# A change to a kernel

A Trainium2 kernel in raw Bass. Each change is traced through the code before it is run; then its result is given, and at the end why.

## The inputs

From the reference program:

~~~python
D_MODEL = 1024
BATCH = 1
SEQ = 512
DEPTH = 1
DEC_BATCH = 8
DEC_SEQ = 8
PAST_LEN = 2048
PAGE_SIZE = 128
M_HEADS = 4
M_HEAD_DIM = 128
M_WIDTH = M_HEADS * M_HEAD_DIM
M_CHUNK = 64
CONV_WIDTH = 4
QK_WIDTH = 2 * M_WIDTH
A_HEADS = 4
A_HEAD_DIM = 128
A_GROUP_WIDTH = A_HEADS * A_HEAD_DIM
WINDOWS = (128, 512, 2048)
DILATIONS = (1, 4, 16)
N_GROUPS = 3
A_OUT_WIDTH = A_GROUP_WIDTH
IN_SPLITS = (QK_WIDTH, M_WIDTH, M_WIDTH, M_HEADS, M_HEADS) + (A_GROUP_WIDTH,) * (3 * N_GROUPS) + (D_MODEL, D_MODEL)
D_IN = sum(IN_SPLITS)
P_HEADS = 8
P_QDIM = 256
P_HALF = P_QDIM // 2
P_NKEYS = 128
P_EXPERTS = P_NKEYS * P_NKEYS
P_TOPK = 16
P_TOKEN_BLOCK = 256
RMS_EPS = 1e-6
kernel_name = 'hybrid_mlstm_dilated_attn_peer_step'
~~~

The reference program's inputs, by name, type and shape:

~~~text
x_prompt: float32 [1, 512, 1024]
x_sample: float32 [8, 8, 1024]
cache_win0_kv: float32 [1, 8, 128, 2, 4, 128]
cache_win1_kv: float32 [1, 8, 512, 2, 4, 128]
cache_win2_kv: float32 [1, 8, 2048, 2, 4, 128]
state_mlstm_C: float32 [1, 8, 4, 128, 128]
state_mlstm_n: float32 [1, 8, 4, 128]
state_mlstm_m: float32 [1, 8, 4]
state_conv: float32 [1, 8, 3, 1024]
c_prompt: float32 [1, 1024]
c_sample: float32 [8, 1024]
w_ada: float32 [1, 1024, 6144]
b_ada: float32 [1, 6144]
g_pre1: float32 [1, 1024]
g_post1: float32 [1, 1024]
g_pre2: float32 [1, 1024]
g_post2: float32 [1, 1024]
w_in: float32 [1, 1024, 8712]
conv_w: float32 [1, 4, 1024]
conv_b: float32 [1, 1024]
b_igate: float32 [1, 4]
b_fgate: float32 [1, 4]
mh_norm_g: float32 [1, 512]
w_a: float32 [1, 512, 1024]
w_b: float32 [1, 512, 1024]
w_out: float32 [1, 1024, 1024]
peer_wq: float32 [1, 1024, 2048]
peer_k1: float32 [1, 128, 128]
peer_k2: float32 [1, 128, 128]
peer_u: float32 [1, 16384, 1024]
peer_v: float32 [1, 16384, 1024]
~~~

## The kernel

This version passes the check below. Parts that the changes do not touch are left out, as marked.

~~~python
from contextlib import ExitStack
import numpy as np
import concourse.bass as bass
from concourse import mybir
F32 = mybir.dt.float32
U32 = mybir.dt.uint32
ALU = mybir.AluOpType
ACT = mybir.ActivationFunctionType
AX = mybir.AxisListType.X
P = 128
D = 1024
KD = D // P
SEQ = 512
PT = SEQ // P
NS, LS = 8, 8
TS = NS * LS
T = SEQ + TS
TH = T // 2
H = 4
G = 3
WINDOWS = (128, 512, 2048)
DILATIONS = (1, 4, 16)
RES = (1, 4, 8)
# ... lines 24 to 27 left out
SLOTS = PH * TOPK
# ... lines 29 to 32 left out
CHUNK = 512
# ... lines 34 to 43 left out
HALF = SEQ // 2
# ... lines 45 to 52 left out
def key_cols(i):
    parity, half = parity_of(i)
    near, own = (2 + half) * P, (1 + half) * P
    return [(0, half * P, near, 0), (1, parity * HALF, own, near), (2, parity * HALF, own, near + own)]
NKMAX = max(sum(n for _, _, n, _ in key_cols(i)) for i in range(PT))
def constants():
# ... lines 59 to 64 left out
    row = np.arange(P)
    smask = np.zeros((P, 2, G * (P + TS)), np.float32)
    for q in range(2):
        own = q * 4 + (row // LS) % 4
        at = row % LS
        for g in range(G):
# ... lines 71 to 73 left out
            new = (own[:, None] == seq[None, :]) & (dist >= 0) & (dist % DILATIONS[g] == 0)
# ... lines 75 to 80 left out
    carry[0:SEQ:P] = 0.0
    carry[SEQ::LS] = 0.0
    restart = np.zeros(T)
    restart[SEQ::LS] = NEG
# ... lines 85 to 104 left out
def placed(nc, name, shape, offset):
    return nc.alloc_sbuf_tensor_at(name, shape, F32, offset=offset)
# ... lines 107 to 119 left out
        self.eng, self.sem, self.n = eng, sem, 0
# ... lines 121 to 124 left out
class FirstInput:
    FIRST = 3
    STAT, ROOT, PIECE, FOLD = 0, 2, 6, 7
    QUARTER = T // 4
    PAIRS = KD // 2
    def __init__(self, nc, k, d, ctx, at_pieces, at_small):
        self.k, self.d = k, d
        sb = lambda n, s: ctx.enter_context(nc.sbuf_tensor(n, s, F32))
        self.w = placed(nc, "ada_w", [P, KD, KD, 2 * P], at_pieces)
        self.part = placed(nc, "ada_part", [P, 2, 2 * P], at_small)
        self.mean = placed(nc, "ada_mean", [P, T], at_small + 2048)
        self.ones = placed(nc, "ada_ones", [P, 32], at_small + 2048 + 4 * T)
        self.pick = placed(nc, "ada_pick", [P, 4, P], at_small + 2048 + 4 * T + 128)
        self.rt, self.rs = (placed(nc, name, [P, self.QUARTER], at_small + 4224 + 4 * T + 4 * self.QUARTER * n)
                            for n, name in enumerate(("ada_rt", "ada_rs")))
# ... lines 140 to 144 left out
        self.ready = [k.sem(f"ada_w_ready{c}") for c in range(KD)]
# ... lines 146 to 153 left out
    def load(self, sp, w):
        d, half = self.d, KD // 2
        sp.dma_start(self.cT[:], d["cT"]).then_inc(self.s_c, 16)
        for n in range(2):
            cs = slice(n * half, (n + 1) * half)
            sp.dma_start(self.k.hT[:, cs, :], d["xT"][:, cs, :]).then_inc(self.s_x[n], 16)
        for c in range(KD):
            sp.dma_start(self.w[:, c], d["w_ada_in"][c]).then_inc(self.ready[c], 16)
            if c % 2:
                sp.dma_start(w[:, c - 1:c + 1, :], d["w_attn_qk"][0][:, c - 1:c + 1, :]).then_inc(self.qk_ready[c // 2], 16)
    def constants(self, act):
        k, d = self.k, self.d
        for dst, src in ((self.fold9, "c_fold9"), (self.bcol, "b_ada"), (self.gcol, "g_pre1")):
            act.dma_start(dst[:], d[src]).then_inc(self.s_const, 16)
        for dst, src in ((k.ident, "c_ident"), (k.sel, "c_sel"), (k.block, "c_block"), (k.fold, "c_fold"), (k.iota, "c_iota")):
            act.dma_start(dst[:], d[src]).then_inc(k.s_const, 16)
# ... lines 170 to 177 left out
    def sums(self, pe):
        Q = self.QUARTER
        pe.wait_ge(self.s_ones, 2)
        for at, (c, done) in enumerate(((0, self.s_sqa), (2, self.s_sqd), (4, self.s_sqa), (6, self.s_sqd))):
            pe.wait_ge(done, at // 2 + 1)
# ... lines 183 to 194 left out
    def piece(self, pe, c):
        pe.wait_ge(self.ready[c], 16)
# ... lines 197 to 225 left out
    def prompt(self, act, c):
# ... lines 227 to 229 left out
        act.activation(k.hT[:, c, 0:SEQ], k.hT[:, c, 0:SEQ], ACT.Identity, scale=k.scale1[:, c, 0:1],
# ... lines 231 to 234 left out
    def modulation(self, dve, c):
        k = self.k
        dve.wait_ge(self.s_fold, c + 1)
        src = self.k.ps[:, self.FOLD, :]
        dve.tensor_scalar(k.shift1[:, c, :], src[:, 0:NC], self.bcol[:, 0, c:c + 1], None, ALU.add)
        dve.tensor_scalar(k.scale1[:, c, :], src[:, NC:2 * NC], self.bcol[:, 1, c:c + 1], self.gcol[:, c:c + 1], ALU.add,
                          ALU.mult).then_inc(self.s_scale, 1)
    def sample(self, dve, chain, c):
        k = self.k
        x = k.hT[:, c, SEQ:T].rearrange("p (s l) -> p s l", s=NS)
# ... lines 245 to 248 left out
class LateModulation:
    CHUNKS = 4 * D // CHUNK
    SLOTS = 1
    BANK = 7
    def __init__(self, nc, k, d, ctx):
        sb = lambda n, s: ctx.enter_context(nc.sbuf_tensor(n, s, F32, side="right"))
        self.k, self.d = k, d
        self.ring = sb("late_ring", [P, self.SLOTS, KD, CHUNK])
        self.bias, self.gain = sb("late_bias", [P, D]), sb("late_gain", [P, D])
        self.rows = sb("late_rows", [P, D])
        self.ready = [k.sem(f"late_w_ready{r}") for r in range(self.SLOTS)]
        self.s_mm, self.s_in, self.s_taken, self.s_rows, self.s_out = (
            k.sem("late_" + n) for n in ("mm", "in", "taken", "rows", "out"))
    def load(self, sp, chunks):
        for w in chunks:
            if w >= self.SLOTS:
                sp.wait_ge(self.s_mm, w - self.SLOTS + 1)
            sp.dma_start(self.ring[:, w % self.SLOTS], self.d["w_ada"][w]).then_inc(
                self.ready[w % self.SLOTS], 16)
# ... lines 268 to 270 left out
    def product(self, pe, w):
        pe.wait_ge(self.ready[w % self.SLOTS], 16 * (w // self.SLOTS + 1))
        if w >= 4:
            pe.wait_ge(self.s_taken, w // 4)
        for c in range(KD):
            for j in range(4):
                mm = pe.matmul(self.k.ps[32 * j:32 * j + 32, self.BANK, (w % 4) * P:(w % 4 + 1) * P], self.k.cs[:, c, :],
                               self.ring[:, w % self.SLOTS, c, j * P:(j + 1) * P], start=c == 0, stop=c == KD - 1)
# ... lines 279 to 287 left out
        if half == 0:
            dve.tensor_tensor(rows[:, o:mid], rows[:, o:mid], gain[:, o:mid], ALU.mult).then_inc(self.s_rows, 1)
        else:
            dve.scalar_tensor_tensor(rows[:, o:mid], rows[:, o:mid], 1.0, gain[:, o:mid], ALU.add,
                                     ALU.mult).then_inc(self.s_rows, 1)
            dve.tensor_tensor(rows[:, mid:], rows[:, mid:], gain[:, mid:], ALU.mult).then_inc(self.s_rows, 1)
    def store(self, sp):
        sp.wait_ge(self.s_rows, 3)
        for j in range(4):
            dst = self.d["rows"].rearrange("n a (w j x) -> n (a w) j x", w=2, j=4)[:, :, j, :]
            sp.dma_start(dst, self.rows[32 * j:32 * j + NC, :].rearrange("n (w x) -> n w x", x=P)).then_inc(self.s_out, 16)
        sp.wait_ge(self.s_out, 64)
        rows = self.d["rows"].rearrange("n j x -> n (j x)")
        sp.dma_start(self.d["rows_of"][0:P], rows[0].partition_broadcast(P)).then_inc(self.s_out, 16)
        for s in range(NS):
            at = P + s * LS
            sp.dma_start(self.d["rows_of"][at:at + LS], rows[1 + s].partition_broadcast(LS)).then_inc(self.s_out, 16)
def weight_ring(nc, k, name, ctx, slots, side=None):
    ring = Shared()
    ring.w = ctx.enter_context(nc.sbuf_tensor(name + "_ring", [P, slots, KD, CHUNK], F32, side=side))
    ring.ready = [k.sem(f"{name}_w_ready{r}") for r in range(slots)]
    ring.slots, ring.loaded = slots, 0
    return ring
def attention_projections(nc, k, d, a, held, late, first):
# ... lines 312 to 318 stand in the diff
            else:
                row = row.rearrange("p (c q) -> p c q", c=2)
                act.activation(row[:, :, 0:TH // 2], by_parity(halves[0]), ACT.Copy)
                act.activation(row[:, :, TH // 2:HALF], by_parity(halves[1][:, 0:SEQ - TH]), ACT.Copy)
            return act.activation(k.qkS[:, H * n + j, :], halves[1][:, SEQ - TH:], ACT.Copy)
        jobs.append(("feature", d["w_attn_qk"][n], take))
    for g in range(G):
        def take(act, j, r, res, g=g):
            return act.activation(a.v[:, j, g, :], res, ACT.Copy)
        jobs.append(("token", d["w_attn_v"][g], take))
    units = []
    for n, (kind, _, _) in enumerate(jobs):
        units += [(n, j) for j in range(CHUNK // P if kind == "feature" else NCH)]
    last_unit = {}
    for u, (n, _) in enumerate(units):
        last_unit[n] = u
    folded = [u for u, (n, j) in enumerate(units) if jobs[n][0] == "token" and j == PT]
    ps, hT = k.ps, k.hT
    def banks(u):
        return (4, 5) if u == 2 else (u % 2, 2 + u % 2)
    wring, ready, slots = held.w, held.ready, held.slots
    s_mm, s_ev, s_half, s_whole = (k.sem(f"ap_{n}") for n in ("mm", "taken", "half", "whole"))
    with nc.Block() as block:
        @block.gpsimd
        def _(pool):
            first.fill(pool)
            for u in range(len(units) - 3):
                pool.wait_ge(s_mm, u + 1)
                for _ in range(1 + u % 2):
                    dst, src = k.rolls.pop()
                    pool.dma_start(dst, src).then_inc(k.s_roll, 16)
        @block.sync
        def _(sp):
            first.load(sp, wring[:, 0])
            for n in range(1, slots):
                sp.dma_start(wring[:, n], jobs[n][1]).then_inc(ready[n], 16)
            a.masks.load(sp)
            late.load(sp, range(1))
            late.load_rows(sp)
            for n in range(slots, len(jobs)):
                sp.wait_ge(s_mm, last_unit[n - slots] + 1)
                late.load(sp, range(n - slots + 1, n - slots + 2))
                sp.dma_start(wring[:, n % slots], jobs[n][1]).then_inc(ready[n % slots], 16)
# ... lines 362 to 368 stand in the diff
                sp.wait_ge(s_ev, last_unit[2 * G + g] + 1)
                sp.dma_start(d["v_p"][g], a.v[:, :, g, :]).then_inc(a.s_kv, 16)
        @block.tensor
        def _(pe):
            def feature(u, j, w, c):
                on = dict(start=c == 0, stop=c == KD - 1)
                left, right = banks(u)
                pe.matmul(ps[:, left, 0:TH], w[:, c, j * P:(j + 1) * P], hT[:, c, 0:TH], **on)
                return pe.matmul(ps[:, right, 0:TH], w[:, c, j * P:(j + 1) * P], hT[:, c, TH:T], **on)
            first.sums(pe)
            pe.wait_ge(first.s_cs, 1)
            pe.wait_ge(first.s_silu, 1)
            first.piece(pe, 0)
            first.spread(pe)
            pe.wait_ge(first.s_const, 48)
            first.folded(pe, 0)
            for c in range(KD):
                if c + 1 < KD:
                    first.piece(pe, c + 1)
                pe.wait_ge(first.qk_ready[c // 2], 16)
                pe.wait_ge(first.s_prompt, c + 1)
                pe.wait_ge(first.s_sample, c + 1)
                for u in range(first.FIRST):
                    mm = feature(u, u, wring[:, 0], c)
# ... lines 393 to 396 left out
            for u in range(first.FIRST, len(units)):
                n, j = units[u]
                if j == 0:
                    pe.wait_ge(ready[n % slots], 16 * (n // slots + (n % slots > 0)))
# ... lines 401 to 422 left out
        def _(dve):
# ... lines 424 to 445 left out
            for f, u in enumerate(folded):
# ... lines 447 to 455 left out
        def _(act):
# ... lines 457 to 474 left out
            for u, (n, j) in enumerate(units):
# ... lines 476 to 488 left out
class Masks:
    def __init__(self, nc, k, d, ctx):
        self.d = d
        self.tile = ctx.enter_context(nc.sbuf_tensor("pa_masks", [P, 2 * NATIVE + 2 * HALF], F32))
        self.loaded = k.sem("pa_masks")
    def load(self, sp):
        sp.dma_start(self.tile[:], self.d["c_masks"]).then_inc(self.loaded, 16)
# ... lines 496 to 498 left out
class MlstmProjections:
    SLOTS = 2
    BANK = 6
    WIDE = CHUNK // 2
    def __init__(self, nc, k, d, m, ctx):
        self.k, self.m = k, m
        self.ring = ctx.enter_context(nc.sbuf_tensor("mp_ring", [P, self.SLOTS, KD, self.WIDE], F32))
        self.ready = [k.sem(f"mp_w_ready{r}") for r in range(self.SLOTS)]
# ... lines 507 to 510 left out
        for load in range(self.loads):
            self.pieces += [(load, j) for j in range(4 if load < 4 else NCH)]
            self.last.append(len(self.pieces))
        self.done_pe = self.done_act = 0
    def load(self, sp, loads):
        for n in loads:
            if n >= self.SLOTS:
                sp.wait_ge(self.s_mm, self.last[n - self.SLOTS])
            sp.dma_start(self.ring[:, n % self.SLOTS], self.weights[n]).then_inc(self.ready[n % self.SLOTS], 16)
    def product(self, pe, count):
        for u in range(self.done_pe, self.done_pe + count):
            n, j = self.pieces[u]
            if j == 0:
                pe.wait_ge(self.ready[n % self.SLOTS], 16 * (n // self.SLOTS + 1))
            if u >= 2:
                pe.wait_ge(self.s_taken, u - 1)
            w, hT, bank = self.ring[:, n % self.SLOTS], self.k.hT, self.BANK + u % 2
# ... lines 528 to 530 left out
                    mm = pe.matmul(self.k.ps[:, bank, 0:TH], w[:, c, j // 2 * P:(j // 2 + 1) * P],
                                   hT[:, c, j % 2 * TH:(j % 2 + 1) * TH], **on)
                else:
                    mm = pe.matmul(self.k.ps[0:tile_rows(j), bank, 0:self.WIDE], hT[:, c, tile_cols(j)], w[:, c, :], **on)
            mm.then_inc(self.s_mm, 1)
        self.done_pe += count
    def take(self, act, count):
        m = self.m
        for u in range(self.done_act, self.done_act + count):
            n, j = self.pieces[u]
            res = self.k.ps[:, self.BANK + u % 2, :]
            act.wait_ge(self.s_mm, u + 1)
            if n < 4:
                b = 2 * n + j // 2
                if j % 2 == 0:
                    ins = act.activation(m.raw[:, b, CW - 1:CW - 1 + TH], res[:, 0:TH], ACT.Copy)
                else:
                    act.activation(m.raw[:, b, CW - 1 + TH:CW - 1 + SEQ], res[:, 0:SEQ - TH], ACT.Copy)
                    out = m.rawS[:, b].rearrange("p (s l) -> p s l", s=NS)[:, :, CW - 1:CW - 1 + LS]
                    ins = act.activation(out, res[:, SEQ - TH:TH].rearrange("p (s l) -> p s l", s=NS), ACT.Copy)
            else:
                r, first = tile_rows(j), n % 2 * H // 2
                ins = act.activation(m.v[0:r, j, first:first + H // 2, 0:P],
                                     res[0:r, 0:self.WIDE].rearrange("p (h n) -> p h n", n=P), ACT.Copy)
# ... lines 555 to 566 stand in the diff
        rden = sb("pa_rden", [P, N])
        s_s, s_max, s_exp, s_norm, s_t, s_te, s_pv, s_o, s_chain = (
            k.sem("pa_" + n) for n in ("scores", "max", "exp", "norm", "turned", "turned_taken", "pv",
                                       "out", "chain"))
        ps = k.ps
        flat = ps[:, 3:6, :].rearrange("p b n -> p (b n)")
        pv = ps[:, 5, CHUNK - P:]
        mp = MlstmProjections(nc, k, d, m, ctx)
        first_pieces = [1] * 10 + [0] * 6
        with nc.Block() as block:
            @block.sync
            def _(sp):
                mp.load(sp, range(mp.SLOTS))
                sp.dma_start(d["v_p"][G - 1], a.v[:, :, G - 1, :]).then_inc(a.s_kv, 16)
# ... lines 581 to 586 stand in the diff
                for s in range(N):
                    pool.wait_ge(s_t, s + 1)
                    for _ in range(min(3 if s % 2 else 2, len(k.rolls))):
                        dst, src = k.rolls.pop()
                        pool.dma_start(dst, src).then_inc(k.s_roll, 16)
            @block.tensor
            def _(pe):
                def scores(s):
                    i, h = steps[s]
                    if s >= 1:
# ... lines 597 to 604 stand in the diff
                    if s + 1 < N:
                        scores(s + 1)
                    mp.product(pe, first_pieces[s])
                    pe.wait_ge(s_norm, s + 1)
                    if s >= 1:
                        pe.wait_ge(s_o, s)
                    nk = sum(n for _, _, n, _ in key_cols(i)) // P
                    for b in range(nk):
                        mm = pe.transpose(flat[:, b * P:(b + 1) * P], prob[:, s % 2, b * P:(b + 1) * P], k.ident[:])
                    mm.then_inc(s_t, 1)
                    mp.product(pe, 1)
                    pe.wait_ge(s_te, s + 1)
                    b = 0
                    for g, first, n, _ in key_cols(i):
                        for t in range(first // P, (first + n) // P):
                            mm = pe.matmul(pv, a.v[:, t, g, h * P:(h + 1) * P],
                                           probT[:, s % 2, b * P:(b + 1) * P], start=b == 0, stop=b == nk - 1)
                            b += 1
                    mm.then_inc(s_pv, 1)
            @block.vector
            def _(dve):
                chain = Chain(dve, s_chain)
                dve.wait_ge(a.masks.loaded, 16)
                for s, (i, h) in enumerate(steps):
                    dve.wait_ge(s_s, s + 1)
# ... lines 630 to 644 left out
            def _(act):
                def turned(s):
                    i, h = steps[s]
# ... lines 648 to 658 left out
                    parity, half = parity_of(i)
                    out = by_parity(k.oaT[:, h, half * HALF:(half + 1) * HALF])[:, parity, :]
                    act.activation(out, pv, ACT.Copy).then_inc(s_o, 1)
                for s, (i, h) in enumerate(steps):
                    nk = sum(n for _, _, n, _ in key_cols(i))
                    act.wait_ge(s_max, s + 1)
                    act.activation(prob[:, s % 2, 0:nk], prob[:, s % 2, 0:nk], ACT.Exp, bias=nb[:, s:s + 1],
                                   scale=SCALE, accum_out=den[:, s:s + 1]).then_inc(s_exp, 1)
                    if s >= 1:
                        turned(s - 1)
                turned(N - 1)
class SampleAttention:
    UNITS = ([(0, 0)] + [(1, r) for r in range(RES[1])], [(2, r) for r in range(4)], [(2, r) for r in range(4, RES[2])])
    PARTS = len(UNITS)
    ALL = sum(UNITS, [])
    NW = len(ALL) * H
    NZ = 2
    SR = 3
    QUADS = 2
    AQ = NS // QUADS
    QT = AQ * LS
    OLD, NEW = G * P, G * TS
    SCORES, NEWS = 5, 7
    TURNED, OUT, SUMS = 5, 7, 3
    def __init__(self, nc, k, d, ctx, ahead):
        self.k, self.d, self.ahead = k, d, ahead
        sb = lambda n, s: ctx.enter_context(nc.sbuf_tensor(n, s, F32))
        self.ring = sb("sa_ring", [P, self.SR, len(self.UNITS[0]) * H * P])
        self.spread = sb("sa_spread", [P, self.NZ, (self.NW + 1) * self.QT])
        self.sc = sb("sa_sc", [P, self.QUADS, self.OLD + self.NEW])
        at_mask = aligned(nc.sbuf_base)
        self.pN = sb("sa_pN", [TS, self.QUADS * G, P])
        self.pT = sb("sa_pT", [P, self.QUADS * G, P])
# ... lines 692 to 698 stand in the diff
            k.sem("sa_" + n) for n in ("zero", "mask", "used", "spread", "news", "max", "exp", "norm", "turned", "taken",
                                       "chain", "out"))
        self.jobs = [(v, s, part) for v in range(2) for s in range(NS) for part in range(self.PARTS)]
    def load(self, sp, jobs):
        d, ring = self.d, self.ring
        for n in jobs:
            v, s, part = self.jobs[n]
            slot = self.slot(n)
            if n > self.SR:
                sp.wait_ge(self.s_used, n - self.SR + 1)
            units = self.UNITS[part]
            small, large = ("vcacheA", "vcacheB") if v else ("kcacheA", "kcacheB")
            src = d[small][s] if part == 0 else d[large][s][:, (part - 1) * 4 * H * P:part * 4 * H * P]
            sp.dma_start(ring[:, slot, 0:len(units) * H * P], src).then_inc(self.ready[slot], 16)
    def slot(self, n):
        return (n - 1) % self.SR
    def zero(self, pool):
        end = self.NW * self.QT
        pool.memset(self.spread[:, 0, end:], 0.0).then_inc(self.s_zero, 1)
        pool.memset(self.spread[:, 0, 0:end], 0.0)
        pool.memset(self.spread[:, 1:], 0.0).then_inc(self.s_zero, 1)
    def places(self, n, g):
        QT = self.QT
        o = [u[0] for u in self.ALL].index(g) * H * QT + QT - LS
# ... lines 723 to 731 left out
    def lay(self, dve, n):
# ... lines 733 to 739 left out
        for g in range(G):
            if n < NS:
                src = self.k.qkS[:, 2 * g * H:(2 * g + 1) * H, s * LS:(s + 1) * LS]
            else:
                src = self.pT[:, s // self.AQ * G + g, :].rearrange("p (h n) -> p h n", h=H)[:, :, a * LS:(a + 1) * LS]
            ins = dve.tensor_copy(self.places(n, g), src.rearrange("p h (j r) -> p r h j", r=RES[g]))
# ... lines 746 to 766 left out
    def product_part(self, pe, n, part):
        ps, QT = self.k.ps, self.QT
        v, s = divmod(n, NS)
        q = s // self.AQ
        job, units = n * self.PARTS + part, self.UNITS[part]
        if part == 0:
            pe.wait_ge(self.s_spread, n + 1)
        if job == 0:
            pe.wait_ge(self.k.s_ahead, 16)
            keys = self.ahead
        else:
            slot = self.slot(job)
            self.arrived[slot] += 16
            pe.wait_ge(self.ready[slot], self.arrived[slot])
            keys = self.ring[:, slot, :]
        w = H * sum(len(u) for u in self.UNITS[:part])
        for u, (g, r) in enumerate(units):
            last = s % self.AQ == self.AQ - 1 and r == RES[g] - 1 and (v == 0 or g == G - 1)
            for h in range(H):
# ... lines 786 to 788 left out
                mm = pe.matmul(o, self.spread[:, n % self.NZ, at:at + QT], keys[:, (u * H + h) * P:(u * H + h + 1) * P],
# ... lines 790 to 793 left out
        smask, ps, sc, OLD, NEW = self.smask, self.k.ps, self.sc, self.OLD, self.NEW
# ... lines 795 to 823 left out
        ps, pN = self.k.ps, self.pN
# ... lines 825 to 849 left out
    def take_out(self, act):
        k, QT = self.k, self.QT
        act.wait_ge(self.s_turned, 2)
        for q in range(self.QUADS):
            ins = act.activation(k.oaT[:, :, SEQ + q * QT:SEQ + (q + 1) * QT],
# ... lines 855 to 866 left out
CG_LOADS = NS * SampleAttention.PARTS
def conv_and_gates(nc, k, d, m, sa):
    RAWS = NS * (CW - 1 + LS)
    with ExitStack() as ctx:
        sb = lambda n, s, dt=F32: ctx.enter_context(nc.sbuf_tensor(n, s, dt))
# ... lines 872 to 880 left out
        ig, fg, lf, e, bb = (placed(nc, "cg_" + n, [H, T], k.keep + 4 * T * j)
                             for j, n in enumerate(("ig", "fg", "lf", "e", "b")))
        mt = carry
        WIDE = CHUNK // 2
        ow = placed(nc, "cg_ow", [P, KD, WIDE], k.keep + 4 * T * 5)
        s_wg, ow_ready, s_om, s_ot = k.sem("cg_wg_ready"), k.sem("cg_ow_ready"), k.sem("cg_o_mm"), k.sem("cg_o_taken")
        mprev = sb("cg_mprev", [H, PT + NS])
        mlast = sb("cg_mlast", [H, PT + NS])
        s_in, s_st, s_gm, s_gt, s_lf, s_f, s_cv, s_silu, s_rows, s_exp, s_tr, s_chain, s_out, s_new, s_mn, s_sc = (
            k.sem("cg_" + n) for n in ("in", "state", "gate_mm", "gate_taken", "logf", "f_abs", "conv", "silu", "rows",
                                       "exp", "turned", "chain", "out", "new", "mnew", "kscale"))
        s_one, s_zero = k.sem("cg_act"), k.sem("cg_rows_zero")
        ps = k.ps
        FIRST_HALVES = (2, 2, 1, 1, 1, 1, 1, 1)
        SECOND = len(FIRST_HALVES)
        HEADS_ORDER = tuple(range(H, 2 * H)) + tuple(range(H))
        def row_of(kind):
            return m.rows[32 * kind:32 * kind + H]
        def rows(t):
            return t[:, 0:SEQ].rearrange("h (c t) -> h c t", c=PT), t[:, SEQ:T].rearrange("h (s l) -> h s l", s=NS)
        with nc.Block() as block:
            @block.sync
            def _(sp):
                sp.dma_start(wg[:], d["w_gates"]).then_inc(s_wg, 16)
# ... lines 905 to 911 stand in the diff
                sp.wait_ge(s_om, NCH)
                sp.dma_start(ow[:], d["w_mlstm"][7]).then_inc(ow_ready, 16)
                for dst, src in ((m.tri[:], "c_tri"), (m.stri[:], "c_stri"), (m.mhg[:], "mh_norm_g")):
                    sp.dma_start(dst, d[src]).then_inc(m.s_const, 16)
                sa.load(sp, range(SECOND + sa.SR, CG_LOADS - sa.PARTS))
                sp.wait_ge(s_mn, 2)
                sp.dma_start(d["m_new"], m.new[:]).then_inc(m.s_new, 16)
                sp.wait_ge(s_new, 2)
                sp.dma_start(d["conv_p"], newp[:]).then_inc(s_out, 16)
                sp.dma_start(d["conv_s"], news[:]).then_inc(s_out, 16)
                sp.dma_start(sa.smask[:].rearrange("p q n -> p (q n)"), d["c_smask"]).then_inc(sa.s_mask, 16)
                sa.load(sp, range(CG_LOADS - sa.PARTS, CG_LOADS))
                sp.wait_ge(s_out, 32)
            @block.gpsimd
            def _(pool):
                sa.zero(pool)
                pool.memset(m.rows, 0.0).then_inc(s_zero, 1)
                pool.memset(m.v[:, :, :, P:WITH], 1.0)
                for at, b in enumerate(HEADS_ORDER[0:H]):
                    pool.wait_ge(s_silu, at + 1)
                    pool.tensor_scalar(m.qk[:, b, :], m.qk[:, b, :], SCALE, None, ALU.mult).then_inc(s_sc, 1)
                pool.wait_ge(s_sc, H)
            @block.tensor
            def _(pe):
# ... lines 936 to 959 left out
                for step in range(KD):
                    for j, (gate, half) in enumerate(GATES):
# ... lines 962 to 976 left out
            def _(act):
# ... lines 978 to 997 left out
                def silu(at):
                    b = HEADS_ORDER[at]
                    act.wait_ge(s_cv, at + 1)
                    act.activation(m.qk[:, b, :], m.qk[:, b, :], ACT.Silu).then_inc(s_silu, 1)
# ... lines 1002 to 1022 left out
            def _(dve):
# ... lines 1024 to 1027 left out
                def conv_states():
# ... lines 1029 to 1034 left out
                    dve.tensor_copy(newp[:], m.raw[:, :, SEQ:SEQ + CW - 1]).then_inc(s_new, 1)
# ... lines 1036 to 1038 left out
                def convolution(b):
                    raw = m.raw[:, b, :]
                    rs = m.rawS[:, b].rearrange("p (s l) -> p s l", s=NS)
                    op, os_ = m.qk[:, b, 0:SEQ], m.qk[:, b, SEQ:T].rearrange("p (s l) -> p s l", s=NS)
                    dve.tensor_scalar(op, raw[:, 0:SEQ], cw[:, b, 0:1], cw[:, b, CW:CW + 1], ALU.mult, ALU.add)
                    chain.step(dve.tensor_scalar(os_, rs[:, :, 0:LS], cw[:, b, 0:1], cw[:, b, CW:CW + 1],
                                                 ALU.mult, ALU.add))
                    for j in range(1, CW):
                        dve.scalar_tensor_tensor(op, raw[:, j:j + SEQ], cw[:, b, j:j + 1], op, ALU.mult, ALU.add)
# ... lines 1048 to 1052 left out
                def gate_rows():
# ... lines 1054 to 1058 left out
                    first = lambda t: t[:, SEQ:T].rearrange("h (s l) -> h s l", s=NS)[:, :, 0]
# ... lines 1060 to 1108 left out
class Merge:
    UNITS = 2 * KD
    ORDER = tuple(range(1, 2 * KD, 2)) + tuple(range(0, 2 * KD, 2))
    GATE, BRANCH = 5, 6
    def __init__(self, nc, k, d, o, ctx):
        self.k, self.d, self.o = k, d, o
        self.sig = ctx.enter_context(nc.sbuf_tensor("mg_sig", [P, 2, 2 * P], F32))
        self.s_gate, self.s_branch, self.s_sig, self.s_taken, self.s_add = (
            k.sem("mg_" + n) for n in ("gate", "branch", "sigmoid", "taken", "add"))
    def load(self, sp, t):
        if t >= 2:
            sp.wait_ge(self.s_branch, t - 1)
        sp.dma_start(self.o.unit[:, t % 2], self.d["w_merge"][self.ORDER[t]]).then_inc(self.o.unit_ready[t % 2], 16)
    def product(self, pe, t):
# ... lines 1123 to 1132 left out
        src = k.oaT if self.ORDER[t] % 2 else k.hmT
        for c in range(H):
            mm = pe.matmul(k.ps[:, self.BRANCH, cols], unit[:, KD + c, :], src[:, c, 0:P], start=c == 0, stop=c == H - 1)
# ... lines 1136 to 1159 left out
def mlstm_and_merge(nc, k, d, m, sa, o):
# ... lines 1161 to 1164 left out
    with ExitStack() as ctx:
        sb = lambda n, s, dt=F32: ctx.enter_context(nc.sbuf_tensor(n, s, dt))
# ... lines 1167 to 1179 left out
        qm = placed(nc, "ml_qm", [P, H, NS * (TS + LS)], m.at_rows)
        vm = placed(nc, "ml_vm", [TS, H, NS, P], m.at_qk)
        mg = Merge(nc, k, d, o, ctx)
        s_out = o.s_states
        s_in, s_pre, s_e, s_w, s_s, s_mid, s_iw, s_h1, s_ms, s_rt, s_hn, s_tr, s_tt, s_c, s_vm, s_su, s_sc, s_dec, s_z, s_qm, s_chain = (
# ... lines 1185 to 1187 left out
        ps = k.ps
# ... lines 1189 to 1197 left out
        with nc.Block() as block:
            @block.sync
            def _(sp):
                sp.dma_start(C0[:], d["C0"]).then_inc(s_in, 16)
                def cache(n, parts=range(sa.PARTS)):
                    sa.load(sp, [n * sa.PARTS + part for part in parts])
                mg.load(sp, 0)
                mg.load(sp, 1)
                cache(NS)
                cache(NS + 1)
                for t in AFTER_SUMS[0]:
                    mg.load(sp, t + 2)
                for c in range(1, NCH):
                    if c < LAST:
                        cache(NS + 2 * c, (0,))
                    for t in BEFORE_SUMS[c]:
                        mg.load(sp, t + 2)
# ... lines 1215 to 1217 left out
                    for t in AFTER_SUMS[c]:
                        if t + 2 < mg.UNITS:
                            mg.load(sp, t + 2)
# ... lines 1221 to 1235 left out
            def _(pool):
# ... lines 1237 to 1239 left out
                for h in range(H):
                    out = qm[:, h, :].rearrange("p (s r) -> p s r", r=TS + LS)[:, :, 0:LS]
                    ins = pool.tensor_copy(out, m.qk[:, h, SEQ:T].rearrange("p (s l) -> p s l", s=NS))
# ... lines 1243 to 1256 left out
            def _(pe):
                def scores(c):
# ... lines 1259 to 1263 left out
                    for h in range(H):
                        o = h * P
                        pe.transpose(ps[0:r, 0, o:o + P], m.qk[:, H + h, cols], k.ident[:])
                        pe.matmul(ps[0:r, 1, o:o + r], k.sel[:, o:o + r], m.M[:, cols], start=True, stop=True)
                        mm = pe.matmul(ps[0:r, 2, o:o + r], m.qk[:, H + h, cols], m.qk[:, h, cols],
                                       start=True, stop=True)
                    mm.then_inc(s_pre, 1)
                def sums(c):
                    r, cols = tile_rows(c), tile_cols(c)
                    pe.wait_ge(s_s, c + 1)
# ... lines 1274 to 1278 left out
                    for h in range(H):
                        vh = m.v[0:r, c, h, 0:WITH]
                        pe.matmul(summed(INTRA, h, r), sT[0:r, h, 0:r], vh, start=True, stop=True)
                        if c < LAST:
                            pe.matmul(summed(INTER, h, r), m.qk[:, h, cols], C[:, h, 0:WITH], start=True, stop=True)
# ... lines 1284 to 1383 left out
            def _(dve):
# ... lines 1385 to 1388 left out
                for c in range(NCH):
# ... lines 1390 to 1398 left out
                    dve.tensor_tensor(sT[0:r, :, 0:r], w[0:r, :, 0:r], by_head(2, r)[:, :, 0:r],
                                      ALU.mult).then_inc(s_s, 1)
# ... lines 1401 to 1463 left out
REST = T - GROUPED
# ... lines 1465 to 1469 left out
FINAL = {i: b for b, (i, _) in enumerate(BLOCKS)}
OPENING = {i: b for b, (i, _) in reversed(list(enumerate(BLOCKS)))}
QUERY_BANK, SCORE_BANK, SUM_BANK, SIDE_BANK = 0, 1, 2, 6
# ... lines 1473 to 1477 left out
PIECES = [(r, h, half, span) for r, (h, spans) in enumerate(ROUNDS) for span in spans for half in range(2)]
ROUND_START = [[r for r, *_ in PIECES].index(at) for at in range(len(ROUNDS))] + [len(PIECES)]
def pieces_for(i, h):
    tile = tile_cols(i)
    return 1 + max(n for n, (_, head, _, span) in enumerate(PIECES)
# ... lines 1483 to 1496 left out
PIECE_AT = {piece_place(n): n for n in range(FIRST_LOOPED, len(PIECES))}
# ... lines 1498 to 1542 left out
WIDE = RING + 3
# ... lines 1544 to 1549 left out
for _n, _s in enumerate(SLOT):
# ... lines 1551 to 1558 left out
def output_and_experts(nc, k, d, e, front):
    with ExitStack() as ctx:
        sb = lambda n, s, dt=F32: ctx.enter_context(nc.sbuf_tensor(n, s, dt))
        ring, gate2, fy = e.ring, e.gf[:, 0:2], e.gf[:, 2]
# ... lines 1563 to 1574 left out
        cand = placed(nc, "pr_cand", [P, TOPK, TOPK], k.at_sel)
        crest = placed(nc, "pr_crest", [P, TOPK, TOPK], k.at_sel + 4 * TOPK * TOPK)
# ... lines 1577 to 1601 left out
        s_keys, s_in, s_q, s_qt, s_sc, s_sct, s_nt, s_ex, s_idx, s_dot, s_gel, s_dg, s_v, s_cf, s_fsq, s_fms, s_frt, s_ft, s_y, s_out, s_chain, s_act = (
            k.sem("pr_" + n) for n in ("keys", "in", "query", "query_taken", "scores", "scores_taken", "top", "exp",
# ... lines 1604 to 1611 left out
        ps = k.ps
        rest_cols = slice(GROUPED, T)
        rows_of = d["rows_of"].rearrange("t (j x) -> t j x", x=D)
        def row(n):
            s = slot(n)
            return ring[:, s, :] if s < RING else e.joined if s == RING else e.wide[:, s - RING - 1, :]
# ... lines 1618 to 1627 left out
        def unit_tile(v):
            if v in RING_HOME:
                return ring[:, RING_HOME[v], 0:(KD + H) * P].rearrange("p (c n) -> p c n", n=P)
            return front.unit[:, side_home(v)[0]]
        with nc.Block() as block:
            @block.sync
            def _(sp):
# ... lines 1635 to 1662 left out
                for g in range(PER * FINAL[PT]):
                    done = PIECE_AT.get(g, -1) + 1
                    if done in ROUND_START[3:-1]:
                        sp.wait_ge(s_q, done)
                        load_query_weights(sp, d, e, ROUND_START.index(done))
# ... lines 1668 to 1686 left out
                    if tile and tile[1] == 0:
                        i = tile[0]
                        sp.wait_ge(s_mm, i + 1)
                        src = d["x_prompt"][i * P:(i + 1) * P] if i < PT else d["x_sample"]
                        sp.dma_start(e.x1(i)[0:tile_rows(i)], src).then_inc(front.s_xr[i - GROUP], 16)
# ... lines 1692 to 1705 left out
            def _(pool):
                for b in range(len(BLOCKS)):
                    pool.wait_ge(s_picked, b + 1)
                    for j in range(TOPK):
# ... lines 1710 to 1720 left out
                        pool.indirect_dma_start(row(n), None, d["uv"],
# ... lines 1722 to 1724 left out
            def _(pe):
# ... lines 1726 to 1768 left out
                def unit1(v):
# ... lines 1770 to 1784 left out
                    src = k.oaT if u % 2 else k.hmT
                    for c in range(H):
                        mm = pe.matmul(ps[:, branches, cols], tile[:, KD + c, :], src[:, c, TILE1], start=c == 0, stop=c == H - 1)
# ... lines 1788 to 1796 left out
                def rest_branch(u):
                    if u >= 1:
                        pe.wait_ge(s_taken, u)
                    src = k.oaT if u % 2 else k.hmT
                    for c in range(H):
                        mm = pe.matmul(ps[:, SIDE_BANK + 1, 0:REST], front.unit[:, u % 2, KD + c, :], src[:, c, rest_cols],
# ... lines 1803 to 1844 left out
                for b, (i, h) in enumerate(BLOCKS):
# ... lines 1846 to 1848 left out
                    for q in range(PER):
                        for j in range(q * BATCH, (q + 1) * BATCH):
                            n = b * TOPK + j
                            pe.wait_ge(s_dg, n + 1)
                            for t, tokens in enumerate(sum_rows(i)):
                                for half in range(2):
                                    o = D + half * CHUNK
                                    mm = pe.matmul(ps[half * TS:(half + 1) * TS, bank + t, :], diag[tokens, slot(n), :],
                                                   row(n)[tokens, o:o + CHUNK], start=b == OPENING[i] and j == 0,
# ... lines 1858 to 1885 left out
            def _(act):
# ... lines 1887 to 1959 left out
                def turned(i):
                    r, bank = tile_rows(i), 4 if i < GROUP else SIDE_BANK
                    act.wait_ge(s_tr, i + 1)
                    src = ps[:, bank:bank + 2, :].rearrange("p b (c t) -> p (b c) t", t=P)
                    act.activation(e.h2T[:, :, tile_cols(i)], src[:, :, 0:r], ACT.Copy).then_inc(s_tt, 1)
# ... lines 1965 to 1971 left out
                def rest_copied(f):
                    act.wait_ge(s_out_mm, f + 1)
                    src, n = ps[:, SIDE_BANK + f % 2, :], REST - TS
                    act.activation(e.x1b[:, 0:PT - GROUP, f * P:(f + 1) * P], src[:, 0:n].rearrange("p (t n) -> p t n", n=P), ACT.Copy)
                    act.activation(e.x1(PT)[:, f * TS:(f + 1) * TS], src[:, n:REST], ACT.Copy).then_inc(s_yT, 1)
# ... lines 1977 to 1993 left out
                for b, (i, h) in enumerate(BLOCKS):
# ... lines 1995 to 2041 left out
            def _(dve):
# ... lines 2043 to 2082 left out
                def dots_of(b, q):
                    for j in range(BATCH):
                        n = b * TOPK + q * BATCH + j
                        dve.wait_ge(arrived[slot(n)], 16 * ARRIVALS[n])
                        u = row(n)[:, 0:D]
# ... lines 2088 to 2200 left out
def build(nc, d):
    with ExitStack() as ctx:
        sb = lambda n, s, dt=F32, c=ctx: c.enter_context(nc.sbuf_tensor(n, s, dt))
# ... lines 2204 to 2207 left out
            return k.early[-1]
        k.s_roll = ctx.enter_context(nc.semaphore("rolled"))
        k.sem = early_sem
        k.ps = ctx.enter_context(nc.psum_tensor("ps", [P, 8, 512], F32))
        k.ident = sb("ident", [P, P])
        k.at_sel = aligned(nc.sbuf_base)
        k.sel = sb("sel", [H, H * P])
        k.block = sb("block", [TS, NS])
        k.fold = sb("fold", [P, TS])
        k.iota = sb("iota", [P, TOPK])
        k.shift1 = sb("shift1", [P, KD, NC])
        k.scale1 = sb("scale1", [P, KD, NC])
        k.rolls = roll_pieces(d)
        k.n_rolls = len(k.rolls)
        trunk = sb("trunk", [P, 2 * KD, T])
        k.hT, k.oaT, k.hmT = trunk[:, 0:KD, :], trunk[:, KD:KD + H, :], trunk[:, KD + H:, :]
        ml, raws = ExitStack(), ExitStack()
        with ExitStack() as att, ExitStack() as beside:
            k.cs = sb("silu_c", [P, KD, 32], F32, att)
            held = weight_ring(nc, k, "ap", beside, NR, "right")
            k.s_const = k.sem("constants")
            k.square = trunk[:, KD:, :]
            k.qkS = sb("qkS", [P, 2 * G * H, TS], F32, att)
            k.vS = sb("vS", [TS, G, H * P], F32, att)
# ... lines 2232 to 2238 stand in the diff
                a.s_kv = k.sem("pa_kv")
                late = LateModulation(nc, k, d, beside)
                a.s_rows_out = late.s_out
                with ExitStack() as start:
                    first = FirstInput(nc, k, d, start, at_qk, at_qk + 4 * KD * KD * 2 * P)
                    attention_projections(nc, k, d, a, held, late, first)
                beside.close()
                o = Shared()
                o.unit = ctx.enter_context(nc.sbuf_tensor("side_unit", [P, 2, KD + H, P], F32, side="right"))
                o.merged = ctx.enter_context(nc.sbuf_tensor("merged", [P, GROUP, KD, P], F32, side="right"))
                k.keep = nc.sbuf_top
                ms = lambda n, s: ml.enter_context(nc.sbuf_tensor(n, s, F32, side="right"))
                m = Shared()
                m.v, m.o = ms("m_v", [P, NCH, H, STEP]), ms("m_o", [P, NCH, H * P])
                rs = lambda n, s: raws.enter_context(nc.sbuf_tensor(n, s, F32, side="right"))
# ... lines 2254 to 2259 stand in the diff
            k.sem = lambda n: ctx.enter_context(nc.semaphore(n))
            at_ring = aligned(nc.sbuf_base)
            sa = SampleAttention(nc, k, d, att, m.keys)
            o.w = placed(nc, "op_w", [P, 2, KD, CHUNK], at_ring)
            o.s_states = k.sem("state_out")
            o.s_w = [k.sem(f"op_w{n}") for n in range(2)]
            o.unit_ready = [k.sem(f"side_unit_ready{u}") for u in range(2)]
            ls = lambda n, s: att.enter_context(nc.sbuf_tensor(n, s, F32))
            m.at_qk = aligned(nc.sbuf_base)
            m.qk = ls("m_qk", [P, 2 * H, T])
            m.at_rows = aligned(nc.sbuf_base)
            m.rows = ls("m_rows", [P, 4, T])[:, 0, :]
            m.M, m.decay = ls("m_M", [H, T]), ls("m_decay", [H, PT + NS])
            m.cols, m.dcols = ls("m_cols", [P, NCH, 4, H]), ls("m_dcols", [P, H, PT + NS])
            m.tri, m.stri, m.mhg = ls("m_tri", [P, P]), ls("m_stri", [P, TS]), ls("m_mhg", [P, H])
            m.new = ls("m_new", [H, 1 + NS])
            m.s_const, m.s_new, m.s_o = k.sem("m_const"), k.sem("m_new_out"), k.sem("m_output_gate")
            conv_and_gates(nc, k, d, m, sa)
            raws.close()
            mlstm_and_merge(nc, k, d, m, sa, o)
            ml.close()
        e = Shared()
        e.x1a, first_h2, e.keysT = sb("x1_first", [P, GROUP, D]), sb("h2_first", [P, D]), sb("pr_keysT", [P, 2, NKEYS])
# ... lines 2283 to 2285 left out
        e.ring = sb("pr_ring", [P, RING, 2 * D])
# ... lines 2287 to 2292 left out
        e.first = trunk[:, 0:4, 0:GROUPED]
# ... lines 2294 to 2304 left out
def kernel(**inputs):
# ... lines 2306 to 2320 left out
    ins = {
# ... lines 2322 to 2335 left out
        "w_merge": np.stack([np.concatenate([by_row(part(14 + br)[:, o:o + P]), by_row(a[name][0][:, o:o + P])], 1)
                             for o in range(0, D, P) for br, name in enumerate(("w_a", "w_b"))]),
# ... lines 2338 to 2351 left out
    for g in range(G):
        c = a[f"cache_win{g}_kv"][0]
        ins[f"cache{g}"] = c.reshape(NS, -1)
        keys = c[:, :, 0].reshape(NS, P, DILATIONS[g], H, P)[:, :, :RES[g]]
        kc.append(keys.transpose(0, 4, 2, 3, 1).reshape(NS, P, -1))
        vc.append(c[:, :, 1].reshape(NS, P, DILATIONS[g], H * P)[:, :, :RES[g]].reshape(NS, P, -1))
    ins["kcacheA"] = np.concatenate(kc[:2], 2)
    ins["kcacheB"] = kc[2]
# ... lines 2360 to 2363 left out
    outs = {
        "y_p": (SEQ, D), "y_s": (TS, D), "kT_p": (G, P, H, SEQ), "v_p": (G, P, PT, W), "kT_s": (G, P, H, TS),
# ... lines 2366 to 2379 left out
    for g in range(G):
        keys, vals = r["kT_p"][g], r["v_p"][g].transpose(1, 0, 2)
        if g:
            keys = keys.reshape(P, H, 2, HALF).transpose(0, 1, 3, 2).reshape(P, H, SEQ)
            vals = vals.reshape(2, 2, P, W).transpose(1, 2, 0, 3)
        keys, vals = keys.transpose(2, 1, 0), vals.reshape(SEQ, H, P)
        keep = min(WINDOWS[g], SEQ)
        win_p.append(np.stack([keys, vals], 1)[SEQ - keep:][None, None])
# ... lines 2388 to 2397 left out
~~~

## The check

Each version is built for the chip and then run in the instruction-level simulator with its race detector on. The run must end, and the outputs must be finite and agree with the reference within bounds. A version can fail by a data race, a semaphore race, a deadlock, NaN or inf, wrong values, a read of memory that it has not written, or a refusal by the build. The simulator fills memory that was never written with NaN and refuses most reads of bytes that still belong to an earlier tile. The race detector takes semaphore waits and drains, with what follows from them, as order. Queue order serves between TensorE's matmuls and transposes, except in the row-tile case below; on another engine it does not order a compute instruction's write after an earlier compute instruction's read, whatever the distance. It also counts as data races, when nothing orders them, two engines on one PSUM bank and 32-partition quadrant, reads included; two matmuls from different row tiles of one tiling mode into one bank and quadrant; and two Pool instructions in which different Q7 cores both read or both write the same 16 partitions, the cores being counted from each operand's start partition. A wait on an engine's compute instruction covers its earlier compute instructions. Most reads of SBUF or PSUM bytes last written under another tensor's name are refused, padding included.

## Change 1, to the kernel above

~~~diff
--- before.py
+++ after.py
@@ -312,7 +312,7 @@
     jobs = []
     for n in range(2 * G):
         def take(act, j, halves, n=n):
-            row = a.qk[:, H * n + j, :]
+            row = a.qk[:, j, n, :]
             if n == 1:
                 act.activation(row[:, 0:TH], halves[0], ACT.Copy)
                 act.activation(row[:, TH:SEQ], halves[1][:, 0:SEQ - TH], ACT.Copy)
@@ -362,7 +362,7 @@
                 done = n - slots
                 if done < 2 * G and done % 2:
                     sp.wait_ge(s_ev, last_unit[done] + 1)
-                    sp.dma_start(d["kT_p"][done // 2], a.qk[:, done * H:(done + 1) * H, :]).then_inc(a.s_kv, 16)
+                    sp.dma_start(d["kT_p"][done // 2], a.qk[:, :, done, :]).then_inc(a.s_kv, 16)
             late.load(sp, range(len(jobs) - slots + 1, late.CHUNKS))
             late.store(sp)
             for g in range(G - 1):
@@ -555,12 +555,13 @@
             ins.then_inc(self.s_taken, 1)
         self.done_act += count
 def prompt_attention(nc, k, d, a, m):
-    steps = [(i, h) for i in range(PT) for h in range(H)]
+    steps = [(i, h) for h in range(H) for i in range(PT)]
     N = len(steps)
     with ExitStack() as ctx:
         sb = lambda n, s, dt=F32: ctx.enter_context(nc.sbuf_tensor(n, s, dt))
         prob = placed(nc, "pa_prob", [P, 2, NKMAX], k.keep)
         probT = placed(nc, "pa_probT", [P, 2, NKMAX], k.keep + 8 * NKMAX)
+        early_keys = placed(nc, "pa_early_keys", [P, SampleAttention.SR, len(SampleAttention.UNITS[0]) * H * P], a.at_qk)
         mx = sb("pa_mx", [P, N, 4])
         nb = sb("pa_nb", [P, N])
         den = sb("pa_den", [P, N])
@@ -581,6 +582,10 @@
                 mp.load(sp, range(mp.SLOTS, mp.loads))
                 sp.dma_start(m.keys, d["kcacheA"][0]).then_inc(k.s_ahead, 16)
                 sp.wait_ge(a.s_kv, 16 * 2 * G)
+                for h, (src, n) in enumerate(((d["kcacheB"][0][:, 0:4 * H * P], 4), (d["kcacheB"][0][:, 4 * H * P:], 4),
+                                              (d["kcacheA"][1], 5))):
+                    sp.wait_ge(s_s, PT * (h + 1))
+                    sp.dma_start(early_keys[:, h, 0:n * H * P], src).then_inc(k.s_first[h], 16)
                 sp.wait_ge(a.s_rows_out, 16 * (4 + 1 + NS))
             @block.gpsimd
             def _(pool):
@@ -597,8 +602,8 @@
                         pe.wait_ge(s_max, s)
                     for g, first, n, _ in key_cols(i):
                         own = parity_tile(i) * P
-                        mm = pe.matmul(ps[:, g, 0:n], a.qk[:, 2 * g * H + h, own:own + P],
-                                       a.qk[:, (2 * g + 1) * H + h, first:first + n], start=True, stop=True)
+                        mm = pe.matmul(ps[:, g, 0:n], a.qk[:, h, 2 * g, own:own + P],
+                                       a.qk[:, h, 2 * g + 1, first:first + n], start=True, stop=True)
                     mm.then_inc(s_s, 1)
                 scores(0)
                 for s, (i, h) in enumerate(steps):
@@ -692,7 +697,7 @@
         self.smask = placed(nc, "sa_smask", [P, self.QUADS, self.OLD + self.NEW], at_mask)
         self.oN = self.sc[:, 0, 0:self.QUADS * P].rearrange("p (q n) -> p q n", q=self.QUADS)
         self.mx, self.nb, self.den, self.rden = (sb("sa_" + n, [P, self.QUADS]) for n in ("mx", "nb", "den", "rden"))
-        self.ready = [k.sem(f"sa_ready{r}") for r in range(self.SR)]
+        self.ready = k.s_first
         self.arrived = [0] * self.SR
         (self.s_zero, self.s_mask, self.s_used, self.s_spread, self.s_news, self.s_nb, self.s_exp, self.s_norm, self.s_turned,
          self.s_taken, self.s_chain, self.s_out) = (
@@ -905,7 +910,6 @@
                 sp.dma_start(ow[:], d["w_mlstm"][6]).then_inc(ow_ready, 16)
                 for dst, src in ((gb[:], "b_gates"), (m0[:], "m0"), (carry[:], "c_carry"), (restart[:], "c_restart")):
                     sp.dma_start(dst, d[src]).then_inc(s_in, 16)
-                sa.load(sp, range(1, 1 + sa.SR))
                 for dst, src in ((state[:], "stateT"), (cw[:], "conv_w")):
                     sp.dma_start(dst, d[src]).then_inc(s_st, 16)
                 sa.load(sp, range(1 + sa.SR, SECOND + sa.SR))
@@ -2232,7 +2236,8 @@
             with ExitStack() as pa:
                 a = Shared()
                 at_qk = aligned(nc.sbuf_base)
-                a.qk = sb("a_qk", [P, 2 * G * H, SEQ], F32, pa)
+                a.at_qk = at_qk
+                a.qk = sb("a_qk", [P, H, 2 * G, SEQ], F32, pa)
                 at_v = aligned(nc.sbuf_base)
                 a.v = sb("a_v", [P, PT, G, H * P], F32, pa)
                 a.masks = Masks(nc, k, d, pa)
@@ -2254,6 +2259,7 @@
                 m.raw, m.rawS = rs("m_raw", [P, 2 * H, CW - 1 + SEQ]), rs("m_rawS", [P, 2 * H, NS * (CW - 1 + LS)])
                 m.keys = m.o[:].rearrange("p t n -> p (t n)")
                 k.s_ahead = ctx.enter_context(nc.semaphore("sa_ahead"))
+                k.s_first = [ctx.enter_context(nc.semaphore(f"sa_ready{r}")) for r in range(SampleAttention.SR)]
                 prompt_attention(nc, k, d, a, m)
             nc.clear_and_free_semaphores(k.early)
             nc.all_engine_barrier()
~~~

### Trace

1. Hunks in order.
   - `take`: the q/k destination becomes `a.qk[:, j, n, :]`.
   - kT store: the source becomes `a.qk[:, :, done, :]`.
   - `prompt_attention`: `steps` becomes head-major. A new tensor `pa_early_keys`, [P, 3, 2560], is placed at `a.at_qk`.
   - sync stream: three DMAs into `early_keys`, each behind `s_s >= PT * (h + 1)`, each raising `k.s_first[h]` by 16.
   - scores: both operands use the new `a.qk` index.
   - `SampleAttention`: `self.ready = k.s_first`.
   - `conv_and_gates`: `sa.load(sp, range(1, 1 + sa.SR))` is removed.
   - `build`: `a.at_qk` is recorded, `a_qk` becomes [P, H, 2 * G, SEQ], and `k.s_first` is made.

2. Layout of `a_qk`. The old index of kind n, head j was row 4n + j; the new one is row 6j + n. Both cover 24 rows of 512 floats, 49152 bytes per partition. First unit (n=0, j=0) goes to row 0, a middle unit (n=3, j=2) to row 15, the last (n=5, j=3) to row 23. Scores for group g read `a.qk[:, h, 2 * g, ...]` and `a.qk[:, h, 2 * g + 1, ...]`, the rows kinds 2g and 2g+1 wrote. `row` is still [P, 512], so the `"p (c q)"` rearrangement holds.

3. The kT store. For done = 1, 3, 5 the source is [P, 4, 512] with an in-partition step of 3072 elements, and dim 0 still steps partitions. The destination `kT_p[done // 2]` is (P, H, SEQ). The wait `s_ev >= last_unit[done] + 1` covers all four heads of that kind. The store is sound.

4. Step order. Does head-major order break a buffer? Everything printed is indexed by s: `prob[:, s % 2]`, `nb[:, s:s + 1]`, `first_pieces[s]`. Tile and head come from `steps[s]`. Score widths are 256+128+128 = 512 for half 0 and 384+256+256 = 896 for half 1; `flat` holds 1536 and its last 128 are `pv`, so a change of width between neighbours fits. `probT` is read over the same nk blocks as the turn covers. The masking code is left out, but `steps` is what it iterates. No fault shows in the printed lines.

5. Are the early DMAs racing with scores? A slot is 5·4·128·4 = 10240 bytes; a head of `a_qk` is 6·512·4 = 12288 bytes.
   - Slot 0 is bytes 0 to 10240, inside head 0. It waits for `s_s >= 4`: steps 0 to 3, all of head 0.
   - Slot 1 is 10240 to 20480, heads 0 and 1. It waits for 8.
   - Slot 2 is 20480 to 30720, heads 1 and 2. It waits for 12.

   `s_s` is incremented by the last score matmul of a step, and a wait on it covers the earlier ones. The other readers of those bytes are the kT stores; `sp.wait_ge(a.s_kv, 16 * 2 * G)` is 96, which is three kT stores and three v_p stores, all of them. That suspicion closes.

6. Could the new waits hang? The sync queue has already issued all `mp` loads, the keys load and the v_p store, so the tensor stream needs nothing that comes after them. `s_s` reaches 16 in the end, past the largest wait of 12. No cycle.

7. Semaphores. `k.s_first` comes from `ctx.enter_context(nc.semaphore(...))`, not `k.sem`, so it is not in `k.early` and is not cleared by `clear_and_free_semaphores`. No wait in that block covers the three DMAs, but the consumer waits: `self.arrived[slot] += 16` from 0, then `pe.wait_ge(self.ready[slot], 16)`. Each slot has one semaphore, and job 4 reloads slot 0 only after `s_used >= 2`. The Trainium skill's DMA page says that only the full 16 means all data landed, and that is what is waited for.

8. Contents. With three parts per sample, job 1 is (0, 0, 1): `kcacheB[0]`, first 2048 columns. Job 2 is (0, 0, 2), the second 2048. Job 3 is (0, 1, 0): `kcacheA[1]`, 2560 columns. `slot(n)` is (n - 1) % 3, giving 0, 1, 2. The three sources in the new loop match, with n = 4, 4, 5 units.

9. Address. `pa_early_keys` starts at `at_qk`, the aligned base after `qkS` and `vS` on the left side. After `pa` closes, `sa_ring` is the first tensor taken from that base, so slots coincide in bytes, provided the unprinted lines allocate nothing lasting in between. By value the keys would be found.

10. Under which name are those bytes read? `SampleAttention.__init__` keeps `self.ring = sb("sa_ring", ...)`, a separate tensor. `product_part` for jobs 1 to 3 takes `keys = self.ring[:, slot, :]` and hands it to `pe.matmul`. With `sa.load(sp, range(1, 1 + sa.SR))` gone, who writes `sa_ring` before job 1? The next load printed is `range(1 + sa.SR, SECOND + sa.SR)`, starting with job 4, which waits for `s_used >= 2`, hence for use of job 1. So nothing writes slots 0 to 2 as `sa_ring` before their first reads. The last writer of the bytes is `pa_early_keys`. The check refuses most reads of bytes last written under another tensor's name. The existing first job avoids this: `m.keys` is a view of `m.o` itself and is passed as `ahead`, so writer and reader share the tensor `m_o`. The new path has no such view.

11. Remaining places. Job 0 still reads `self.ahead` after `k.s_ahead`. `o.w` at `at_ring` is declared as before and untouched by the diff. `sa_spread` starts past the ring's 30720 bytes and is filled by `zero`, away from the early slots.

12. Weighing. Layout, order, overwrite timing, counts and contents all close. The remaining finding is certain on every schedule: the first matmul of job 1 reads `sa_ring` slot 0, whose bytes were written only as `pa_early_keys`. The forecast is a refused read of another tile's data, before any value can be compared.

Verdict before the run: it reads memory that it has not written, or goes out of bounds (chance of passing: 5 in 100).

### Result

The version read memory that it had not written, or went out of bounds.

~~~text
RuntimeError: Attempt to read data for sbuf tensor sa_ring (id: 52) accessed memory that's potentially conflicting with
  - pa_early_keys_1555 (line 106, 
~~~

## Trying a fix

Step 10 found it: `sa_ring` (id 52) is the tensor read, and `pa_early_keys_1555`, made by `placed` at line 106, is the last writer; the message is cut there. One tensor must serve all writes and reads, while `sa_ring` only keeps the space reserved.

~~~diff
--- before.py
+++ after.py
@@ -562,5 +562,5 @@
         prob = placed(nc, "pa_prob", [P, 2, NKMAX], k.keep)
         probT = placed(nc, "pa_probT", [P, 2, NKMAX], k.keep + 8 * NKMAX)
-        early_keys = placed(nc, "pa_early_keys", [P, SampleAttention.SR, len(SampleAttention.UNITS[0]) * H * P], a.at_qk)
+        early_keys = k.early_keys = placed(nc, "pa_early_keys", [P, SampleAttention.SR, len(SampleAttention.UNITS[0]) * H * P], a.at_qk)
         mx = sb("pa_mx", [P, N, 4])
         nb = sb("pa_nb", [P, N])
@@ -689,5 +689,6 @@
         self.k, self.d, self.ahead = k, d, ahead
         sb = lambda n, s: ctx.enter_context(nc.sbuf_tensor(n, s, F32))
-        self.ring = sb("sa_ring", [P, self.SR, len(self.UNITS[0]) * H * P])
+        sb("sa_ring", [P, self.SR, len(self.UNITS[0]) * H * P])
+        self.ring = k.early_keys
         self.spread = sb("sa_spread", [P, self.NZ, (self.NW + 1) * self.QT])
         self.sc = sb("sa_sc", [P, self.QUADS, self.OLD + self.NEW])
~~~

The early DMAs, the later `sa.load` calls and `product_part` now all use `pa_early_keys`, so the refusal should go. The reservation keeps every later address and adds no bytes. The patch needs `at_qk` to equal the base of `sa_ring`; left-out lines could shift it, and then `sa_spread` would be struck. The printed allocations make equality likely. A fault in the masking under the new step order could still show in the values. Chance of passing: 85 in 100.

The patched version passed the check.

The run confirms that the name mismatch caused the refusal, and shows no second fault; it was not run on a chip. If the two addresses agree, as is likely, the patch only quiets the check: the program moves and reads the same bytes. It gives up no part of the change. "One tensor must serve all writes and reads" is too strong: by the stated rule, reading only jobs 1 to 3 through the early tensor would also do, though that was not run. "Then `sa_spread` would be struck" holds only if the base of `sa_ring` lies below `at_qk`; if a lasting allocation moved it above, the loads would first fall on that allocation instead.

## Why change 1 failed

The check's stated rule refuses most reads of bytes last written under another tensor's name. Before the change, `sa.load(sp, range(1, 1 + sa.SR))` wrote the first three slots through `self.ring`, the tensor that `product_part` reads. The semaphore waits order the data, and a chip reads addresses, not names, so at an equal address only the checker objects (not run on a chip).

The trace in hindsight. Step 10 decided it. Recounted: slots of 10240 bytes, heads of 12288, waits of 4, 8 and 12, `s_kv` at 96, score widths 512 and 896; all hold. Step 12's "written only as" should read last written, since the same bytes held `a_qk` before. Step 9 rested on left-out allocations for the equal address; the message shows only overlap, and the patched version makes equality likely, as it loads every later job at `at_qk` while `sa_ring` reserves the space, and a ring elsewhere would leave those loads over other tensors. Step 4 rested partly on the left-out masking code. The patched version keeps the head-major order, the early waits and the semaphores, so the doubts closed in steps 2 to 7 are settled for the simulator, not for the chip.

To carry over. When a load is moved earlier through a new tensor placed over a later tensor's bytes, check that the later reads go through the tensor that was written, since this check refuses most reads of bytes last written under another name even where address and order are right.
